# A change to a kernel

A Trainium2 kernel in Tile. Each change is traced through the code before it is run; then its result is given, and at the end why.

## The inputs

From the reference program:

~~~python
D_MODEL = 1024
BATCH = 1
SEQ = 256
DEPTH = 4
CTX_LEN = 256
GRID_W = 64
N_MIXERS = 3
N_SGU_LAYERS = (DEPTH + 2) // 3
N_RWKV_LAYERS = (DEPTH + 1) // 3
N_MLA_LAYERS = DEPTH // 3
RMS_EPS = 1e-6
SGU_WIDTH = 2 * D_MODEL
SGU_CHUNK = 128
SGU_GROUPS = 8
SGU_GROUP_W = SGU_WIDTH // SGU_GROUPS
RWKV_HEAD = 64
RWKV_WIDTH = D_MODEL
RWKV_HEADS = RWKV_WIDTH // RWKV_HEAD
RWKV_DECAY_LORA = 64
RWKV_ICLR_LORA = 64
RWKV_LN_EPS = 64e-5
RWKV_N_LERP = 6
MLA_HEADS = 16
MLA_NOPE = 128
MLA_ROPE = 64
MLA_QK_DIM = MLA_NOPE + MLA_ROPE
MLA_VDIM = 128
MLA_Q_RANK = 768
MLA_KV_RANK = 256
MLA_WIDTH = MLA_HEADS * MLA_VDIM
MLA_QBLOCK = 128
MLA_SCALE = MLA_QK_DIM ** -0.5
ROPE_BASE = 10000.0
ROPE_FREQS_PER_AXIS = MLA_ROPE // 4
kernel_name = 'hybrid_sgu_rwkv7_mla_dit_trunk'
~~~

The reference program's inputs, by name, type and shape:

~~~text
x: float32 [1, 256, 1024]
c: float32 [1, 1024]
ctx: float32 [1, 256, 1024]
c_ctx: float32 [1024]
ada_w: float32 [4, 1024, 3072]
ada_b: float32 [4, 3072]
sgu_w_in: float32 [2, 1024, 6144]
sgu_gain: float32 [2, 2048]
sgu_w_s: float32 [2, 8, 128, 128]
sgu_b_s: float32 [2, 8, 128]
sgu_w_out: float32 [2, 2048, 1024]
rwkv_mu: float32 [1, 6, 1024]
rwkv_w_in: float32 [1, 4, 1024, 1024]
rwkv_w_lora1: float32 [1, 2, 1024, 64]
rwkv_w_lora2: float32 [1, 2, 64, 1024]
rwkv_w0: float32 [1, 2, 1024]
rwkv_a_lora1: float32 [1, 2, 1024, 64]
rwkv_a_lora2: float32 [1, 2, 64, 1024]
rwkv_a0: float32 [1, 2, 1024]
rwkv_k_k: float32 [1, 1024]
rwkv_k_a: float32 [1, 1024]
rwkv_r_k: float32 [1, 16, 64]
rwkv_ln_gain: float32 [1, 1024]
rwkv_ln_bias: float32 [1, 1024]
rwkv_w_out: float32 [1, 1024, 1024]
mla_w_in: float32 [1, 1024, 3136]
mla_q_norm: float32 [1, 768]
mla_kv_norm: float32 [1, 256]
mla_w_uq: float32 [1, 768, 3072]
mla_w_ukv: float32 [1, 256, 4096]
mla_qk_gain_q: float32 [1, 192]
mla_qk_gain_k: float32 [1, 192]
mla_w_out: float32 [1, 2048, 1024]
~~~

## The kernel

This version passes the check below. Parts that the changes do not touch are left out, as marked.

~~~python
from contextlib import ExitStack
import numpy as np
import concourse.bass as bass
import concourse.tile as tile
from concourse import mybir
F32 = mybir.dt.float32
F32R = mybir.dt.float32r
AF = mybir.ActivationFunctionType
ALU = mybir.AluOpType
AX = mybir.AxisListType
PSUM = bass.MemoryType.PSUM
D = 1024
KD = 8
T = 512
RMS_EPS = 1e-6
def fm_tiles(w, kb, ob):
    n = w.shape[1] // (ob * 128)
    return np.ascontiguousarray(w.reshape(kb, 128, n, ob * 128).transpose(2, 1, 0, 3).reshape(n, 128, kb * ob * 128))
def tm_tiles(w, kc, nc=512):
    k, n = w.shape
    t = w.reshape(k // (128 * kc), kc, 128, n // nc, nc).transpose(3, 0, 2, 1, 4)
    return np.ascontiguousarray(t.reshape(-1, 128, kc * nc))
def cols(v):
    return v.reshape(-1, 128).T
def layout(inp):
    a = {k: np.asarray(v) for k, v in inp.items()}
    o = {}
# ... lines 28 to 41 stand in the diff
    for c, nm in enumerate("rkvz"):
        o["rw_" + nm] = fm_tiles(a["rwkv_w_in"][0, c], 8, 2)
    o["rw_o"] = fm_tiles(a["rwkv_w_out"][0], 8, 2)
    for nm in "wa":
        o[f"rw_{nm}1"] = fm_tiles(a[f"rwkv_{nm}_lora1"][0].transpose(1, 0, 2).reshape(D, 128), 8, 1)
        o[f"rw_{nm}2"] = a[f"rwkv_{nm}_lora2"][0].reshape(128, D)
    o["rw_vec"] = np.stack([cols(a["rwkv_mu"][0, c]) for c in range(6)]
# ... lines 49 to 52 left out
    o["masks"] = np.tile(np.concatenate([strict, incl], 1), (2, 1))
    o["bd"] = np.kron(np.eye(2, dtype=f), np.ones((64, 64), f))
    w = a["mla_w_in"][0]
    o["ml_cq"] = fm_tiles(w[:, 0:768], 8, 2)
    o["ml_ckv"] = fm_tiles(w[:, 768:1024], 8, 2)
    wr = w[:, 1024:1088]
    o["ml_kr"] = fm_tiles(np.concatenate([wr, wr], 1), 8, 1)
# ... lines 60 to 70 stand in the diff
    ti = np.arange(256)
    inv = (10000.0 ** (-np.arange(16, dtype=f) / f(16))).astype(f)
    ang = np.concatenate([(ti // 64).astype(f)[:, None] * inv, (ti % 64).astype(f)[:, None] * inv], 1)
    o["rope"] = np.stack([np.tile(fn(ang).astype(f).T, (4, 1)) for fn in (np.cos, np.sin)], 1)
    sw = np.zeros((64, 64), f)
    sw[np.arange(32) + 32, np.arange(32)] = -1.0
    sw[np.arange(32), np.arange(32) + 32] = 1.0
    o["swap"] = np.kron(np.eye(2, dtype=f), sw)
    o["ident"] = np.eye(128, dtype=f)
    o["sel2"] = (np.arange(128)[:, None] % 32 == np.arange(2)[None, :]).astype(f)
    return {k: np.ascontiguousarray(v) for k, v in o.items()}
def body(tc, I, out, upto=4, dbg=None):
# ... lines 83 to 92 stand in the diff
            return env["a"].tile(list(shape), dtype, tag="b", name=name, bufs=env["nb"])
        return env["a"].tile(list(shape), dtype, tag="a", name=name, bufs=env["na"])
# ... lines 95 to 108 stand in the diff
        t = const.tile(list(shape), F32, name=name)
        nc.sync.dma_start(out=t, in_=src)
        return t
    cond = load("cond", I["cond"], [128, KD, 2])
    xT = const.tile([128, KD, T], F32, name="xT")
    for k in range(KD):
        nc.sync.dma_start(out=xT[:, k, :], in_=I["xT"][:, k, :])
    ident = load("ident", I["ident"], [128, 128])
    sel2 = load("sel2", I["sel2"], [128, 2])
    ada_b = load("ada_b", I["ada_b"], [128, 4, 24])
    ones = const.tile([128, 128], F32, name="ones")
    nc.gpsimd.memset(ones, 1.0)
    eps = const.tile([128, 1], F32, name="eps")
    nc.gpsimd.memset(eps, RMS_EPS)
    def wload(src, n=2048):
# ... lines 124 to 131 stand in the diff
    scp = const.tile([128, KD, 32], F32, name="scp")
    nc.gpsimd.memset(scp, 0.0)
    th = small("th", [128, KD, 2])
    S.activation(th, cond, AF.Tanh, scale=0.5)
# ... lines 136 to 148 stand in the diff
                for kk in range(4):
                    k = h * 4 + kk
                    PE.matmul(pm[32 * kk:32 * kk + 32, :], scp[:, k, :], raws[h][:, kk * 512:(kk + 1) * 512],
                              start=(h == 0), stop=(h == 1), tile_position=(0, 32 * kk))
            m4 = at("m4")
            V.tensor_copy(m4, pm)
# ... lines 155 to 173 stand in the diff
        return [(c, max(t0, 256 * c), 256 * c + 256) for c in range(2) if 256 * c + 256 > t0]
# ... lines 175 to 184 stand in the diff
        r = norm_rstd(t0)
        for k in range(KD):
            h = at("h")
            V.tensor_tensor(h[:, t0:T], xT[:, k, t0:T], r[:, t0:T], ALU.mult)
            for c, a, b in segs(t0):
                S.activation(h[:, a:b], h[:, a:b], AF.Identity, scale=m[:, 8 + k, c:c + 1], bias=m[:, k, c:c + 1])
            split(h[:, t0:T], hs[k][:, :, t0:T])
    def pair(name, n=T):
        return env["a"].tile([128, 2, n], F32R, tag="p" if n == T else "a", name=name, bufs=env["npair"] if n == T else env["na"])
# ... lines 194 to 196 left out
    def mm3(p, whi, wlo, x, start, stop):
        if x.shape[2] == 256:
            PE.matmul(p, whi, x, start=start, stop=False)
            PE.matmul(p[:, 0:256], wlo, x[:, 0], start=False, stop=stop)
        else:
            PE.matmul(p, whi, x[:, 0], start=start, stop=False)
            PE.matmul(p, whi, x[:, 1], start=False, stop=False)
            PE.matmul(p, wlo, x[:, 0], start=False, stop=stop)
    def both(p, n, name="pb"):
        t = at(name, shape=(128, n))
        S.copy(t, p[:, 0:n])
# ... lines 208 to 222 stand in the diff
                                           in1=xT[:, o, t0:T], op0=ALU.mult, op1=ALU.add)
            else:
                for c, a, b in segs(t0):
                    V.scalar_tensor_tensor(out=xT[:, o, a:b], in0=p[:, a:b], scalar=m[:, 16 + o, c:c + 1],
                                           in1=xT[:, o, a:b], op0=ALU.mult, op1=ALU.add)
            if sq:
                sq_add(o, t0)
            if done:
                done(o)
    def sgu(j, m, t0, done=None):
        n = T - t0
        tbs = list(range(t0 // 128, 4))
        hs = [pair("hp") for _ in range(KD)]
        gain = load(f"sgu_gain{j}", I[f"sgu_gain{j}"], [128, 16])
        ws = env["a"].tile([128, 8, 128], F32, tag="ws", name="ws")
        nc.sync.dma_start(out=ws, in_=I[f"sgu_ws{j}"])
        bs = env["a"].tile([128, 8, 128], F32, tag="bs", name="bs")
        nc.sync.dma_start(out=bs, in_=I[f"sgu_bs{j}"])
# ... lines 241 to 247 left out
        for c in range(4):
            pv = {tb: ps("pv") for tb in tbs}
            for half in range(2):
                whi, wlo = wload(I[f"sgu_v{j}"][c * 2 + half])
                for kk in range(4):
                    k = half * 4 + kk
                    for tb in tbs:
                        sl = slice(tb * 128, tb * 128 + 128)
                        ws_ = slice(kk * 512, kk * 512 + 512)
                        PE.matmul(pv[tb], hs[k][:, 0, sl], whi[:, ws_], start=k == 0, stop=False)
                        PE.matmul(pv[tb], hs[k][:, 0, sl], wlo[:, ws_], start=False, stop=False)
                        PE.matmul(pv[tb], hs[k][:, 1, sl], whi[:, ws_], start=False, stop=k == 7)
            for tb in tbs:
                if tb % 2 == 0:
                    v2 = env["a"].tile([128, 2, T], F32, tag="p", name="v", bufs=env["npair"])
                v[c, tb] = v2[:, tb % 2, :]
                S.activation(v[c, tb], pv[tb], AF.Gelu_apprx_tanh)
                sq = at("vsq")
                S.activation(sq, v[c, tb], AF.Square, accum_out=ss[:, tb, c:c + 1])
        rs = const.tile([128, 4], F32, tag="rs", name="rs")
        V.tensor_reduce(out=rs[:, t0 // 128:], in_=ss[:, t0 // 128:, :], op=ALU.add, axis=AX.X)
        rsqrt_bc(rs[:, t0 // 128:], rs[:, t0 // 128:], 1.0 / 2048, eps)
        for c in range(4):
            for tb in tbs:
                V.tensor_scalar(v[c, tb], v[c, tb], rs[:, tb:tb + 1], None, ALU.mult)
        sT = []
        nb = n // 128
        for g in range(8):
            pu, pz = [], []
            for nm, dst in (("u", pu), ("z", pz)):
                whi, wlo = wload(I[f"sgu_{nm}{j}"][g])
                for b in range(2):
                    p = ps("p" + nm)
                    for k in range(KD):
                        sl = slice(k * 256 + b * 128, k * 256 + b * 128 + 128)
                        mm3(p, whi[:, sl], wlo[:, sl], hs[k][:, :, t0:T], k == 0, k == 7)
                    dst.append(both(p, 256, nm) if n == 256 else p)
            for b in range(2):
# ... lines 286 to 291 left out
                tz, gu, mx = at("tz", shape=(128, n)), at("gu", shape=(128, n)), at("mx", shape=(128, n))
# ... lines 293 to 295 left out
                V.tensor_tensor(gu, gu, tz, ALU.mult)
                V.scalar_tensor_tensor(out=mx.rearrange("p (c q) -> p c q", c=nb),
                                       in0=pm[:, 0:n].rearrange("p (c q) -> p c q", c=nb), scalar=gh[:, q:q + 1],
                                       in1=bh[:, g, None, :].to_broadcast([128, nb, 128]), op0=ALU.mult, op1=ALU.add)
                V.tensor_tensor(mx, mx, gu, ALU.mult)
# ... lines 301 to 307 stand in the diff
        masks = load("masks", I["masks"], [128, 128])
        bd = load("bd", I["bd"], [128, 128])
        bdm = const.tile([128, 128], F32, name="bdm")
        V.tensor_scalar(bdm, bd, 1.0 / 64, None, ALU.mult)
        half = const.tile([128, 5, 8], F32, name="half")
        V.tensor_scalar(half[:, 0:4, :], vec[:, 6:10, :], 0.5, None, ALU.mult)
        V.tensor_scalar(half[:, 4, :], vec[:, 11, :], 0.5, None, ALU.mult)
        kab = const.tile([128, 8], F32, name="kab")
        V.tensor_scalar(kab, half[:, 4, :], -1.0, 1.0, ALU.mult, ALU.add)
        eps12 = const.tile([128, 1], F32, name="eps12")
        nc.gpsimd.memset(eps12, 1e-12)
# ... lines 319 to 332 stand in the diff
                p = hx.tile([128, 2, 258], F32, tag="hp", name="hp", bufs=8)
                nc.gpsimd.memset(p[:, :, 0:258:257], 0.0)
                t = at("t")
                V.tensor_tensor(t, xT[:, k, :], rstd, ALU.mult)
                for c in range(2):
                    S.activation(p[:, c, 1:257], t[:, c * 256:(c + 1) * 256], AF.Identity, scale=m[:, 8 + k, c:c + 1], bias=m[:, k, c:c + 1])
# ... lines 339 to 353 left out
            def proj(src, ob, n, xs, evac):
                for o in range(n):
                    if o % ob == 0:
                        hi, lo = wload(src[o // ob], 1024 * ob)
                    p = ps("pj")
                    for k in range(KD):
# ... lines 360 to 366 stand in the diff
                def f(o, p):
                    t = hx.tile([128, T], F32, tag="ev", name="ev", bufs=4)
                    if nm == "z":
                        S.activation(t, p, AF.Tanh, scale=0.5)
                        V.scalar_tensor_tensor(out=t, in0=t, scalar=1.0, in1=p, op0=ALU.add, op1=ALU.mult)
                    else:
                        S.copy(t, p)
                    spill[nm, o] = dp.tile([128, T], F32, name=f"{nm}{o}")
                    nc.sync.dma_start(out=spill[nm, o], in_=t)
                return f
            for c, nm in ((1, "k"), (0, "r"), (2, "v"), (3, "z")):
                proj(I["rw_" + nm], 2, 8, lerp(c), keep(nm))
# ... lines 379 to 385 stand in the diff
        nc.gpsimd.memset(cmask, 1.0)
        nc.gpsimd.memset(cmask[:, :, 0:1], 0.0)
        Pt = [st(f"P{i}", [128, 8, 65], 1) for i in range(2)]
        for p in Pt:
            nc.gpsimd.memset(p[:, :, 0:1], 1.0)
        Xb = [st(f"X{i}", [128, 32, 64], 1) for i in range(1)]
# ... lines 392 to 399 left out
        NF, NU = 15, 28
        def features(g, f, pr):
# ... lines 402 to 411 left out
            ko, ro, vo = fetch("k", o), fetch("r", o), fetch("v", o)
            kk = st("f", [128, T], NF)
            S.activation(kk, ko, AF.Identity, scale=vec[:, 10, o:o + 1])
            sq = st("f", [128, T], NF)
# ... lines 416 to 421 left out
            for n in range(2):
# ... lines 423 to 456 left out
                else:
                    vr = st("f", [128, T], NF)
                    S.copy(seg(vr), rev(vo, 1))
                    f["v"][lane] = vr
            V.tensor_tensor(seg(kd[0]), seg(kd[0]), rev(kd[1], 1), ALU.add)
# ... lines 462 to 468 stand in the diff
            EA, ER, BK, UV, H0 = sc
            lanes = [pr, 2 + pr]
            for i2 in range(4):
                ER[pr, i2] = st("u", [128, 2, 2, 2, 64], NU)
                UV[pr, i2] = st("u", [128, 2, 2, 2, 64], NU)
                pv = ps("pv")
# ... lines 475 to 477 left out
                for ii in range(2):
                    i = i2 * 2 + ii
                    ts = slice(i * 64, i * 64 + 64)
                    for n, l in enumerate(lanes):
                        for kind in range(2):
                            for h in range(2):
                                hs, os_ = slice(64 * h, 64 * h + 64), slice(64 - 64 * h, 128 - 64 * h)
                                src = f["BK"[kind]][l]
                                PE.matmul(pe5[h][(hs, os_)[kind], ii, n], src[hs, ts], f["AR"][l][hs, i, :, :], start=True, stop=True)
                        for h in range(2):
                            hs, os_ = slice(64 * h, 64 * h + 64), slice(64 - 64 * h, 128 - 64 * h)
# ... lines 489 to 499 left out
            for i4 in range(2):
                pt = [ps("pbk") for h in range(2)]
                pt4 = [p.rearrange("p (i n k) -> p i n k", i=4, n=2) for p in pt]
                for ii in range(4):
                    ts = slice((i4 * 4 + ii) * 64, (i4 * 4 + ii) * 64 + 64)
                    for n, l in enumerate(lanes):
                        for kind in range(2):
                            for h in range(2):
                                hs, os_ = slice(64 * h, 64 * h + 64), slice(64 - 64 * h, 128 - 64 * h)
# ... lines 509 to 514 left out
                for ii in range(4):
                    i = i4 * 4 + ii
                    for n, l in enumerate(lanes):
                        for h in range(2):
                            hs, os_ = slice(64 * h, 64 * h + 64), slice(64 - 64 * h, 128 - 64 * h)
# ... lines 520 to 522 left out
        def inverse(g, EA):
# ... lines 524 to 531 left out
            dg = Tm.rearrange("p t s -> p (t s)")[:, 0:1024:33]
# ... lines 533 to 570 left out
        def chain(g, f, sc, X):
# ... lines 572 to 574 left out
            for i in range(8):
                i2, ii = i // 2, i % 2
                for pr in range(2):
# ... lines 578 to 580 left out
                    p2 = lambda nm: ps(nm)[:, 0:128].rearrange("p (n v) -> p n v", n=2)
# ... lines 582 to 607 left out
                    py = [ps("py")[:, 0:64] for n in range(2)]
# ... lines 609 to 611 left out
                    for n, l, h, hs in heads:
                        PE.matmul(py[n][hs], uv[:, h, ii, n], er[:, h, ii, n], start=s0 is None, stop=True)
                    for n, l in enumerate(lanes):
                        S.copy(Y[:, l, i * 64:i * 64 + 64], py[n])
                    if i < 7:
                        Sst[pr] = Sn
            return Y
# ... lines 619 to 632 stand in the diff
                rsqrt_bc(sq, pq, 1.0, epsln)
                V.tensor_tensor(y, y, sq, ALU.mult)
                S.activation(y, y, AF.Identity, scale=vec[:, 13, o:o + 1], bias=vec[:, 14, o:o + 1])
                V.tensor_tensor(y, y, f["bonus"][pr], ALU.add)
# ... lines 637 to 639 left out
        for g in range(4):
            f = {"AR": [None] * 4, "B": [None] * 4, "K": [None] * 4, "PC": st("PC", [128, 4, 8], 2), "bonus": [None] * 2, "v": [None] * 4}
            sc = ([st("EA", [128, 32, 64], 2) for h in range(2)], {}, {}, {}, {})
# ... lines 643 to 646 left out
            Y = chain(g, f, sc, X)
            finish(g, f, Y)
        sstack.close()
        with phase("1o", 6, 8):
            for o in range(KD):
                t = at("s")
# ... lines 653 to 665 stand in the diff
            nc.sync.dma_start(out=rope, in_=I["rope"])
            swap = tl("swap", [128, 128], 1)
            nc.sync.dma_start(out=swap, in_=I["swap"])
# ... lines 669 to 857 stand in the diff
            store(k)
    ctx.close()
def kernel(**inputs):
    import concourse.bacc as _bacc
# ... lines 862 to 873 left out
~~~

## The check

Each version is built for the chip and then run in the instruction-level simulator with its race detector on. The run must end, and the outputs must be finite and agree with the reference within bounds. A version can fail by a data race, a semaphore race, a deadlock, NaN or inf, wrong values, a read of memory that it has not written, or a refusal by the build. The simulator fills memory that was never written with NaN and refuses most reads of bytes that still belong to an earlier tile. Tile gives a tile its slot at its first write; tiles of one tag take their slots in the order in which the code first writes them, while other ready work may be reordered; a deadlock over slots is found when the kernel is built. The race detector takes semaphore waits and drains, with what follows from them, as order. Queue order serves between TensorE's matmuls and transposes, except in the row-tile case below; on another engine it does not order a compute instruction's write after an earlier compute instruction's read, whatever the distance. It also counts as data races, when nothing orders them, two engines on one PSUM bank and 32-partition quadrant, reads included; two matmuls from different row tiles of one tiling mode into one bank and quadrant; and two Pool instructions in which different Q7 cores both read or both write the same 16 partitions, the cores being counted from each operand's start partition. A wait on an engine's compute instruction covers its earlier compute instructions. Most reads of SBUF or PSUM bytes last written under another tensor's name are refused, padding included.

## Change 1, to the kernel above

~~~diff
--- before.py
+++ after.py
@@ -28,14 +28,16 @@
     f = np.float32
     o["xT"] = np.concatenate([a["ctx"][0], a["x"][0]], 0).T.reshape(KD, 128, T).transpose(1, 0, 2)
     o["cond"] = np.stack([cols(a["c_ctx"]), cols(a["c"][0])], -1)
-    o["ada_w"] = a["ada_w"].reshape(4, KD, 128, 6, 512).transpose(0, 3, 2, 1, 4).reshape(4, 6, 128, KD * 512)
+    o["ada_w0"] = a["ada_w"][0].reshape(KD, 128, 6, 512).transpose(2, 1, 0, 3).reshape(6, 128, KD * 512)
+    o["ada_wT"] = a["ada_w"][1:4].transpose(0, 2, 1).reshape(3, 12, 2, 128, D).transpose(0, 1, 3, 2, 4).reshape(3, 12, 128, 2 * D)
+    o["condr"] = np.stack([a["c_ctx"], a["c"][0]])[None]
     o["ada_b"] = np.stack([cols(a["ada_b"][i]) for i in range(4)], 1)
     for j in range(2):
         w = a["sgu_w_in"][j]
         o[f"sgu_u{j}"] = fm_tiles(w[:, 0:2048], 8, 2)
         o[f"sgu_v{j}"] = tm_tiles(w[:, 2048:4096], 4)
         o[f"sgu_z{j}"] = fm_tiles(w[:, 4096:6144], 8, 2)
-        o[f"sgu_o{j}"] = fm_tiles(a["sgu_w_out"][j], 16, 1)
+        o[f"sgu_o{j}"] = np.concatenate([fm_tiles(a["sgu_w_out"][j][i * D:(i + 1) * D], 8, 2) for i in range(2)])
         o[f"sgu_gain{j}"] = cols(a["sgu_gain"][j])
         o[f"sgu_ws{j}"] = a["sgu_w_s"][j].transpose(2, 0, 1)
         o[f"sgu_bs{j}"] = np.broadcast_to(a["sgu_b_s"][j][None], (128, 8, 128))
@@ -60,11 +62,11 @@
     o["ml_z"] = fm_tiles(w[:, 1088:3136], 8, 2)
     uq = a["mla_w_uq"][0].reshape(768, 16, 192)
     o["ml_qn"] = fm_tiles(np.ascontiguousarray(uq[:, :, 0:128]).reshape(768, 2048), 6, 2)
-    o["ml_qr"] = fm_tiles(np.ascontiguousarray(uq[:, :, 128:192]).reshape(768, 1024), 6, 2)
+    qr = fm_tiles(np.ascontiguousarray(uq[:, :, 128:192]).reshape(768, 1024), 6, 1)
     ukv = a["mla_w_ukv"][0].reshape(256, 16, 256)
-    o["ml_kv"] = np.concatenate([fm_tiles(np.ascontiguousarray(ukv[:, :, 0:128]).reshape(256, 2048), 2, 4),
-                                 tm_tiles(np.ascontiguousarray(ukv[:, :, 128:256]).reshape(256, 2048), 2)], 2)
-    o["ml_o"] = fm_tiles(a["mla_w_out"][0], 16, 1)
+    o["ml_kv"] = np.concatenate([fm_tiles(np.ascontiguousarray(ukv[:, :, 0:128]).reshape(256, 2048), 2, 2),
+                                 tm_tiles(np.ascontiguousarray(ukv[:, :, 128:256]).reshape(256, 2048), 2, 256), qr], 2)
+    o["ml_o"] = np.concatenate([fm_tiles(a["mla_w_out"][0][i * D:(i + 1) * D], 8, 2) for i in range(2)])
     gq, gk = a["mla_qk_gain_q"][0], a["mla_qk_gain_k"][0]
     o["ml_vec"] = np.concatenate([cols(a["mla_q_norm"][0]), cols(a["mla_kv_norm"][0])]
                                  + [np.stack([g[0:128], np.tile(g[128:192], 2)], 1) for g in (gq, gk)], 1)
@@ -83,10 +85,20 @@
     nc = tc.nc
     ctx = ExitStack()
     const = ctx.enter_context(tc.tile_pool(name="const", bufs=1))
-    pp = ctx.enter_context(tc.tile_pool(name="ps", bufs=8, space=PSUM))
     V, S, PE = nc.vector, nc.scalar, nc.tensor
-    def ps(name):
-        return pp.tile([128, 512], F32, tag="ps", name=name)
+    def ps(name, tag=None):
+        tag = tag or env["ps"][0][0]
+        return env["pp"].tile([128, 512], F32, tag=tag, name=name, bufs=dict(env["ps"])[tag])
+    def pool(stack, name, **kw):
+        return stack.enter_context(tc.tile_pool(name=name, bufs=1, reuse_waits="tile", **kw))
+    def act_set(name):
+        tc.keep_in_program_order(S.preload_act_table_set(name))
+    def interleave(*flows):
+        flows = [iter(f) for f in flows]
+        while flows:
+            for f in list(flows):
+                if next(f, flows) is flows:
+                    flows.remove(f)
     env = {}
     def at(name, dtype=F32, shape=(128, 512)):
         if shape[1] <= 256 and env["nb"]:
@@ -95,14 +107,15 @@
     def small(name, shape, dtype=F32):
         return const.tile(list(shape), dtype, name=name)
     class phase:
-        def __init__(self, name, na, npair, raw=3, nb=0):
-            self.name, self.na, self.npair, self.raw = name, na, npair, raw
-            env["nb"] = nb
+        def __init__(self, name, na, npair, raw=3, nb=0, psum=(("ps", 8),)):
+            self.name = name
+            self.set = {"na": na, "npair": npair, "raw": raw, "nb": nb, "ps": psum}
         def __enter__(self):
             self.stack = ExitStack()
-            env["w"] = self.stack.enter_context(tc.tile_pool(name="w" + self.name, bufs=2))
-            env["a"] = self.stack.enter_context(tc.tile_pool(name="a" + self.name, bufs=1))
-            env["na"], env["npair"], env["raw"] = self.na, self.npair, self.raw
+            env.update(self.set)
+            env["w"] = pool(self.stack, "w" + self.name)
+            env["a"] = pool(self.stack, "a" + self.name)
+            env["pp"] = pool(self.stack, "p" + self.name, space=PSUM)
         def __exit__(self, *e):
             self.stack.close()
     def load(name, src, shape):
@@ -124,8 +137,8 @@
         wp = env["w"]
         raw = wp.tile([128, 2048], F32, tag="raw", name="raw", bufs=env["raw"])
         nc.sync.dma_start(out=raw[:, :n], in_=src)
-        hi = wp.tile([128, 2048], F32R, tag="hi", name="hi")
-        lo = wp.tile([128, 2048], F32R, tag="lo", name="lo")
+        hi = wp.tile([128, 2048], F32R, tag="hi", name="hi", bufs=2)
+        lo = wp.tile([128, 2048], F32R, tag="lo", name="lo", bufs=2)
         S.copy(hi[:, :n], raw[:, :n])
         V.tensor_tensor(lo[:, :n], raw[:, :n], hi[:, :n], ALU.subtract)
         return hi, lo
@@ -136,13 +149,13 @@
     V.scalar_tensor_tensor(out=th, in0=th, scalar=1.0, in1=cond, op0=ALU.add, op1=ALU.mult)
     V.tensor_scalar(scp[:, :, 0:2], th, 0.5, None, ALU.mult)
     mods = [const.tile([128, 24, 2], F32, name=f"mod{i}") for i in range(4)]
-    def ada(i):
+    def ada_first(chunks):
         pt = ps("adaT")
-        for n in range(6):
+        for n in chunks:
             raws = []
             for h in range(2):
                 raw = env["w"].tile([128, 2048], F32, tag="raw", name="raw", bufs=env["raw"])
-                nc.sync.dma_start(out=raw, in_=I["ada_w"][i, n, :, h * 2048:(h + 1) * 2048])
+                nc.sync.dma_start(out=raw, in_=I["ada_w0"][n, :, h * 2048:(h + 1) * 2048])
                 raws.append(raw)
             pm = ps("adap")
             for h in range(2):
@@ -155,19 +168,45 @@
             for q in range(4):
                 f = n * 4 + q
                 PE.matmul(pt[:, 2 * f:2 * f + 2], m4[:, q * 128:(q + 1) * 128], sel2, start=True, stop=True)
-        m = mods[i]
-        for c in range(2):
-            V.tensor_tensor(m[:, :, c], pt[:, 0:48].rearrange("p (f c) -> p f c", c=2)[:, :, c], ada_b[:, i, :], ALU.add)
-        V.tensor_scalar(m[:, 8:16, :], m[:, 8:16, :], 1.0, None, ALU.add)
-        return m
-    state = {"acc": None}
+            f = slice(n * 4, n * 4 + 4)
+            for c in range(2):
+                V.tensor_tensor(mods[0][:, f, c], pt[:, 0:48].rearrange("p (f c) -> p f c", c=2)[:, f, c], ada_b[:, 0, f], ALU.add)
+            if n in (2, 3):
+                V.tensor_scalar(mods[0][:, f, :], mods[0][:, f, :], 1.0, None, ALU.add)
+    def ada_rest():
+        with ExitStack() as stack:
+            p = pool(stack, "ada")
+            scb = p.tile([128, 2, D], F32, name="scb")
+            t = p.tile([128, 2, D], F32, tag="raw", name="t", bufs=2)
+            nc.sync.dma_start(out=scb, in_=I["condr"].to_broadcast([128, 2, D]))
+            S.activation(t, scb, AF.Tanh, scale=0.5)
+            V.scalar_tensor_tensor(out=t, in0=t, scalar=1.0, in1=scb, op0=ALU.add, op1=ALU.mult)
+            V.tensor_scalar(scb, t, 0.5, None, ALU.mult)
+            junk = p.tile([128, D], F32, name="junk")
+            for i in range(1, 4):
+                m = mods[i]
+                for t in range(12):
+                    raw = p.tile([128, 2, D], F32, tag="raw", name="adaw", bufs=2)
+                    nc.sync.dma_start(out=raw, in_=I["ada_wT"][i - 1, t].rearrange("p (f k) -> p f k", f=2))
+                    for f in range(2):
+                        for c in range(2):
+                            if c or (i < 3 and (i < 2 or t < 8)):
+                                V.scalar_tensor_tensor(out=junk, in0=raw[:, f, :], scalar=1.0, in1=scb[:, c, :], op0=ALU.mult,
+                                                       op1=ALU.mult, accum_out=m[:, t * 2 + f, c:c + 1])
+                    yield
+                for c in range(2):
+                    n = 24 if c or i < 2 else 16 if i < 3 else 0
+                    if n:
+                        V.tensor_tensor(m[:, 0:n, c], m[:, 0:n, c], ada_b[:, i, 0:n], ALU.add)
+                        V.tensor_scalar(m[:, 8:16, c], m[:, 8:16, c], 1.0, None, ALU.add)
+    accp = pool(ctx, "acc")
+    state = {"acc": accp.tile([128, T], F32, name="acc")}
     def sq_add(k, t0):
         n = T - t0
         if k == 0:
-            state["acc"] = at("acc")
             S.activation(state["acc"][:, t0:T], xT[:, k, t0:T], AF.Square)
         else:
-            sq = at("sq")
+            sq = accp.tile([128, T], F32, tag="sq", name="sq", bufs=2)
             S.activation(sq[:, t0:T], xT[:, k, t0:T], AF.Square)
             V.tensor_tensor(state["acc"][:, t0:T], state["acc"][:, t0:T], sq[:, t0:T], ALU.add)
     def segs(t0):
@@ -175,10 +214,10 @@
     def rsqrt_bc(dst, src, scale, bias):
         S.activation(dst, src, AF.Ln, scale=scale, bias=bias)
         S.activation(dst, dst, AF.Exp, scale=-0.5)
-    def norm_rstd(t0):
+    def norm_rstd(t0, r=None):
         p = ps("ssq")
         PE.matmul(p[:, t0:T], ones, state["acc"][:, t0:T], start=True, stop=True)
-        r = at("rstd")
+        r = at("rstd") if r is None else r
         rsqrt_bc(r[:, t0:T], p[:, t0:T], 1.0 / D, eps)
         return r
     def norm_mod(m, t0, hs):
@@ -208,15 +247,14 @@
         if n == 256:
             V.tensor_tensor(t, t, p[:, 256:512], ALU.add)
         return t
-    def out_proj(src, kb, sT, m, t0, sq=True, done=None):
-        ob = 16 // kb
+    def out_proj(src, sT, m, t0, sq=True, done=None):
         for o in range(KD):
             p = ps("op")
-            if o % ob == 0:
-                hi, lo = wload(src[o // ob])
-            for k in range(kb):
-                sl = slice((k * ob + o % ob) * 128, (k * ob + o % ob + 1) * 128)
-                mm3(p, hi[:, sl], lo[:, sl], sT[k], k == 0, k == kb - 1)
+            if o % 2 == 0:
+                hi, lo = wload(src[o // 2])
+            for k in range(8):
+                sl = slice((k * 2 + o % 2) * 128, (k * 2 + o % 2 + 1) * 128)
+                mm3(p, hi[:, sl], lo[:, sl], sT[k], k == 0, k == 7)
             if t0:
                 for c in range(2):
                     V.scalar_tensor_tensor(out=xT[:, o, t0:T], in0=p[:, c * 256:c * 256 + 256], scalar=m[:, 16 + o, 1:2],
@@ -301,7 +339,10 @@
                 s = pair("s", n)
                 split(mx, s)
                 sT.append(s)
-        out_proj(I[f"sgu_o{j}"], 16, sT, m, t0, sq=j == 0, done=done)
+            if g % 4 == 3:
+                last = g == 7
+                out_proj(I[f"sgu_o{j}"][4 * (g // 4):4 * (g // 4) + 4], sT, m, t0, sq=last and j == 0, done=done if last else None)
+                sT = []
     KAPPA2 = 0.5 * float(np.exp(-0.5))
     def rwkv(m):
         vec = load("rw_vec", I["rw_vec"], [128, 15, 8])
@@ -319,14 +360,14 @@
         epsln = const.tile([128, 1], F32, name="epsln")
         nc.gpsimd.memset(epsln, 64e-5)
         lstack = ExitStack()
-        lp = lstack.enter_context(tc.tile_pool(name="rkv", bufs=1, side="right"))
+        lp = pool(lstack, "rkv", side="right")
         wl = lp.tile([128, T], F32, name="wl")
         al = lp.tile([128, T], F32, name="al")
         dp = lstack.enter_context(tc.tile_pool(name="dram", bufs=1, space=bass.MemoryType.DRAM))
         spill = {}
         hstack = ExitStack()
         with phase("1", 5, 16):
-            hx = hstack.enter_context(tc.tile_pool(name="hx", bufs=1, side="right"))
+            hx = pool(hstack, "hx", side="right")
             hp, xx = [], []
             rstd = norm_rstd(0)
             for k in range(KD):
@@ -360,7 +401,6 @@
                         sl = slice((k * ob + o % ob) * 128, (k * ob + o % ob + 1) * 128)
                         mm3(p, hi[:, sl], lo[:, sl], xs[k], k == 0, k == KD - 1)
                     evac(o, p)
-            ada(2)
             proj(I["rw_w1"], 1, 1, lerp(4), lambda o, p: S.activation(wl, p, AF.Tanh))
             proj(I["rw_a1"], 1, 1, lerp(5), lambda o, p: S.copy(al, p))
             def keep(nm):
@@ -379,7 +419,9 @@
             hstack.close()
         sT = [None] * KD
         sstack = ExitStack()
-        sp = sstack.enter_context(tc.tile_pool(name="scan", bufs=1))
+        sp = pool(sstack, "scan")
+        env["ps"] = (("ps", 8),)
+        env["pp"] = pool(sstack, "pscan", space=PSUM)
         def st(tag, shape, bufs, dtype=F32):
             return sp.tile(list(shape), dtype, tag=tag, name=tag, bufs=bufs)
         cmask = st("cmask", [128, 8, 64], 1)
@@ -462,7 +504,7 @@
             V.scalar_tensor_tensor(out=kd[0], in0=kd[0], scalar=vec[:, 12, o:o + 1], in1=ro, op0=ALU.mult, op1=ALU.mult)
             p = ps("bon")
             PE.matmul(p, bd, kd[0], start=True, stop=True)
-            b = st("bonus", [128, T], 4)
+            b = st("bonus", [128, T], 2)
             V.tensor_tensor(b, p, vo, ALU.mult)
             f["bonus"][pr] = b
         def scores(f, sc, pr):
@@ -619,14 +661,14 @@
         def finish(g, f, Y):
             for pr in range(2):
                 o = g * 2 + pr
-                z = st("fin", [128, T], 4)
+                z = st("fin", [128, T], 3)
                 nc.sync.dma_start(out=z, in_=spill["z", o])
-                y = st("fin", [128, T], 4)
+                y = st("fin", [128, T], 3)
                 V.tensor_tensor(seg(y), seg(Y[:, pr, :]), rev(Y[:, 2 + pr, :], 1), ALU.add)
                 pm = ps("pmean")
                 PE.matmul(pm, bdm, y, start=True, stop=True)
                 V.tensor_tensor(y, y, pm, ALU.subtract)
-                sq = st("fin", [128, T], 4)
+                sq = st("fin", [128, T], 3)
                 S.activation(sq, y, AF.Square)
                 pq = ps("pvar")
                 PE.matmul(pq, bdm, sq, start=True, stop=True)
@@ -653,13 +695,14 @@
                 nc.sync.dma_start(out=t, in_=spill["s", o])
                 sT[o] = pair("s")
                 split(t, sT[o])
-            out_proj(I["rw_o"], 8, sT, m, 0)
+            out_proj(I["rw_o"], sT, m, 0)
         lstack.close()
     def mla(m):
-        with phase("2", 6, 1, 2, 17):
+        with phase("2", 0, 0, 2, psum=(("pA", 4), ("pB", 4))):
             ep = env["a"]
             def tl(tag, shape, bufs, dtype=F32):
                 return ep.tile(list(shape), dtype, tag=tag, name=tag, bufs=bufs)
+            q256 = [128, 256]
             vec = tl("vec", [128, 12], 1)
             nc.sync.dma_start(out=vec, in_=I["ml_vec"])
             rope = tl("rope", [128, 2, 256], 1)
@@ -669,189 +712,222 @@
             lsc = tl("lsc", [128, 1], 1)
             nc.gpsimd.memset(lsc, float(-0.5 * np.log(192.0)))
             X = slice(256, 512)
-            hs = [[tl("hs", [128, 2, 256], 24, F32R) for _ in range(KD)] for c in range(2)]
-            hx = hs[1]
-            r = norm_rstd(0)
+            hs = [[None] * KD for c in range(2)]
+            r = norm_rstd(0, tl("lt", [128, T], 3))
+            act_set("exp_and_others")
             for k in range(KD):
-                h = at("h")
+                h = tl("lt", [128, T], 3)
                 V.tensor_tensor(h, xT[:, k, :], r, ALU.mult)
-                for c, a, b in segs(0):
+                for c, a, b in segs(0)[::-1]:
+                    hs[c][k] = tl("hx" if c else "s", [128, 2, 256], 8 if c else 16, F32R)
                     S.activation(h[:, a:b], h[:, a:b], AF.Identity, scale=m[:, 8 + k, c:c + 1], bias=m[:, k, c:c + 1])
                     split(h[:, a:b], hs[c][k])
-            def fm2(w, ob, o):
-                t = at("fm2")
-                for c in range(2):
-                    p = ps("fm")
-                    for k in range(KD):
-                        sl = slice((k * ob + o) * 128, (k * ob + o + 1) * 128)
-                        mm3(p, w[0][:, sl], w[1][:, sl], hs[c][k], k == 0, k == KD - 1)
-                    tc_ = t[:, c * 256:c * 256 + 256]
-                    S.copy(tc_, p[:, 0:256])
-                    V.tensor_tensor(tc_, tc_, p[:, 256:512], ALU.add)
-                return t
-            def fm(w, ob, o, xs, n):
-                p = ps("fm")
+            hx = hs[1]
+            def mm256(w, ob, o, xs, dst):
+                p = ps("fm", "pA")
                 for k, x in enumerate(xs):
                     sl = slice((k * ob + o) * 128, (k * ob + o + 1) * 128)
                     mm3(p, w[0][:, sl], w[1][:, sl], x, k == 0, k == len(xs) - 1)
-                return both(p, n, "fm")
-            def latent(blocks, g0, width, n):
+                S.copy(dst, p[:, 0:256])
+                V.tensor_tensor(dst, dst, p[:, 256:512], ALU.add)
+            def latent(blocks, g0, width, n, tag):
                 acc = None
                 for b in blocks:
-                    sq = at("lsq", shape=(128, n))
+                    sq = tl("lt", [128, T], 3)[:, 0:n]
                     S.activation(sq, b, AF.Square)
                     if acc is None:
                         acc = sq
                     else:
                         V.tensor_tensor(acc, acc, sq, ALU.add)
-                p = ps("lss")
+                p = ps("lss", "pB")
                 PE.matmul(p[:, 0:n], ones, acc, start=True, stop=True)
-                r = at("lr", shape=(128, n))
+                r = tl("e", [128, T], 2)[:, 0:n]
                 rsqrt_bc(r, p[:, 0:n], 1.0 / width, eps)
                 res = []
                 for i, b in enumerate(blocks):
                     V.scalar_tensor_tensor(out=b, in0=b, scalar=vec[:, g0 + i:g0 + i + 1], in1=r, op0=ALU.mult, op1=ALU.mult)
-                    x = tl("lat%d" % n, [128, 2, n], len(blocks), F32R)
+                    x = tl(tag, [128, 2, n], len(blocks), F32R)
                     split(b, x)
                     res.append(x)
                 return res
+            zs = []
+            for t in range(8):
+                w = wload(I["ml_z"][t])
+                for o in range(2):
+                    z = tl("z", q256, 16)
+                    mm256(w, 2, o, hx, z)
+                    tz = tl("t1", q256, 5)
+                    S.activation(tz, z, AF.Tanh, scale=0.5)
+                    V.scalar_tensor_tensor(out=z, in0=tz, scalar=1.0, in1=z, op0=ALU.add, op1=ALU.mult)
+                    zs.append(z)
+            act_set("natural_log_exp_and_others")
+            cq = []
+            for t in range(3):
+                w = wload(I["ml_cq"][t])
+                for o in range(2):
+                    if o == 0:
+                        cv = tl("v", [128, 2, 256], 4)
+                    cq.append(cv[:, o])
+                    mm256(w, 2, o, hx, cq[-1])
             w = wload(I["ml_ckv"][0])
-            ckv = latent([fm2(w, 2, o) for o in range(2)], 6, 256, T)
+            ckv = []
+            for o in range(2):
+                ckv.append(tl("s", [128, T], 16))
+                for c in range(2):
+                    mm256(w, 2, o, hs[c], ckv[-1][:, c * 256:c * 256 + 256])
             w = wload(I["ml_kr"][0], 1024)
-            kr = fm2(w, 1, 0)
-            krs = tl("krs", [128, T], 1)
-            S.activation(krs, kr, AF.Square)
+            kr = tl("s", [128, T], 16)
+            for c in range(2):
+                mm256(w, 1, 0, hs[c], kr[:, c * 256:c * 256 + 256])
+            cq = latent(cq, 0, 768, 256, "cq")
+            ckv = latent(ckv, 6, 256, T, "ckv")
+            krs = tl("krs", [64, T], 1)
+            S.activation(krs, kr[0:64], AF.Square)
             krg = tl("krg", [128, T], 1)
             S.activation(krg, kr, AF.Identity, scale=vec[:, 11:12])
             def rotate(dst, src):
-                p = ps("sw")
+                p = ps("sw", "pA")
                 PE.matmul(p[:, 0:256], swap, src, start=True, stop=True)
-                t = at("rot", shape=(128, 256))
+                t = tl("t1", q256, 5)
                 V.tensor_tensor(t, p[:, 0:256], rope[:, 1], ALU.mult)
                 V.tensor_tensor(dst, src, rope[:, 0], ALU.mult)
                 V.tensor_tensor(dst, dst, t, ALU.add)
-            krr = at("krr", shape=(128, 256))
+            krr = tl("t1", q256, 5)
             rotate(krr, krg[:, X])
             V.tensor_copy(krg[:, X], krr)
-            cq = []
-            for t in range(3):
-                w = wload(I["ml_cq"][t])
-                cq += [fm(w, 2, o, hx, 256) for o in range(2)]
-            cq = latent(cq, 0, 768, 256)
-            sT = []
-            for c in range(4):
-                w = wload(I["ml_kv"][c])
-                vv = []
+            def project(g, d):
+                w = wload(I["ml_kv"][g], 1792)
+                kss, d["kn"], kraw = [], [], []
+                d["krh"] = tl("hx", [128, T], 8)
+                for hh in range(2):
+                    p = ps("kn", "pA")
+                    for k in range(2):
+                        sl = slice(k * 256 + hh * 128, k * 256 + hh * 128 + 128)
+                        mm3(p, w[0][:, sl], w[1][:, sl], ckv[k], k == 0, k == 1)
+                    t = tl("hx", [128, T], 8)
+                    S.copy(t, p)
+                    sq = tl("lt", [128, T], 3)
+                    S.activation(sq, t, AF.Square)
+                    V.tensor_tensor(sq[0:64], sq[0:64], krs, ALU.add)
+                    p = ps("kss", "pA")
+                    PE.matmul(p, ones, sq, start=True, stop=True)
+                    kss.append(p)
+                    kraw.append(t)
+                    yield
+                d["v"] = []
                 for tb in range(4):
-                    p = ps("pv")
+                    if tb % 2 == 0:
+                        p = ps("pv", "pA")
+                        t = tl("v", [128, 2, 256], 4)
                     for k in range(2):
-                        sl, ws = slice(tb * 128, tb * 128 + 128), slice(1024 + k * 512, 1536 + k * 512)
-                        PE.matmul(p, ckv[k][:, 0, sl], w[0][:, ws], start=k == 0, stop=False)
-                        PE.matmul(p, ckv[k][:, 0, sl], w[1][:, ws], start=False, stop=False)
-                        PE.matmul(p, ckv[k][:, 1, sl], w[0][:, ws], start=False, stop=k == 1)
-                    t = tl("v", [128, 512], 5)
-                    S.copy(t, p)
-                    vv.append(t)
-                kn, krh = [], []
-                for hh in range(4):
-                    hf = slice(64 * (hh % 2), 64 * (hh % 2) + 64)
-                    p = ps("kn")
-                    for k in range(2):
-                        sl = slice(k * 512 + hh * 128, k * 512 + hh * 128 + 128)
-                        mm3(p, w[0][:, sl], w[1][:, sl], ckv[k], k == 0, k == 1)
-                    sq = at("ksq")
-                    S.activation(sq, p, AF.Square)
-                    V.tensor_tensor(sq[0:64], sq[0:64], krs[0:64], ALU.add)
-                    p2 = ps("kss")
-                    PE.matmul(p2, ones, sq, start=True, stop=True)
-                    r = at("kr")
-                    rsqrt_bc(r, p2, 1.0 / 192, eps)
-                    t = tl("kn", [128, T], 5)
-                    V.scalar_tensor_tensor(out=t, in0=p, scalar=vec[:, 10:11], in1=r, op0=ALU.mult, op1=ALU.mult)
-                    kn.append(t)
-                    if hh % 2 == 0:
-                        krh.append(tl("krh", [128, T], 3))
-                    V.tensor_tensor(krh[-1][hf], krg[hf], r[hf], ALU.mult)
-                wr = wload(I["ml_qr"][c], 1536)
-                qr, qo, qrs = [], [], []
-                for i in range(2):
-                    t = fm(wr, 2, i, cq, 256)
-                    sq = at("qrs", shape=(128, 256))
+                        sl, ws = slice(tb * 128, tb * 128 + 128), slice(512 + k * 256, 768 + k * 256)
+                        pp_ = p[:, (tb % 2) * 256:(tb % 2) * 256 + 256]
+                        PE.matmul(pp_, ckv[k][:, 0, sl], w[0][:, ws], start=k == 0, stop=False)
+                        PE.matmul(pp_, ckv[k][:, 0, sl], w[1][:, ws], start=False, stop=False)
+                        PE.matmul(pp_, ckv[k][:, 1, sl], w[0][:, ws], start=False, stop=k == 1)
+                    if tb % 2:
+                        S.copy(t.rearrange("p a b -> p (a b)"), p)
+                        yield
+                    d["v"].append(t[:, tb % 2])
+                for hh in range(2):
+                    hf = slice(64 * hh, 64 * hh + 64)
+                    r = tl("lt", [128, T], 3)
+                    rsqrt_bc(r, kss[hh], 1.0 / 192, eps)
+                    V.scalar_tensor_tensor(out=kraw[hh], in0=kraw[hh], scalar=vec[:, 10:11], in1=r, op0=ALU.mult, op1=ALU.mult)
+                    d["kn"].append(kraw[hh])
+                    V.tensor_tensor(d["krh"][hf], krg[hf], r[hf], ALU.mult)
+                    yield
+                qo, ro, qrs = tl("qo", q256, 2), tl("qr", q256, 2), tl("t1", q256, 5)
+                wq = (w[0][:, 1024:1792], w[1][:, 1024:1792])
+                mm256(wq, 1, 0, cq, qo)
+                S.activation(qrs, qo, AF.Square)
+                S.activation(qo, qo, AF.Identity, scale=vec[:, 9:10])
+                yield
+                rotate(ro, qo)
+                d["qo"], d["qr"], d["qn"] = qo, ro, []
+                yield
+                w = wload(I["ml_qn"][g], 1536)
+                pq = ps("qss", "pA")
+                for hh in range(2):
+                    hf = slice(64 * hh, 64 * hh + 64)
+                    t = tl("qn", q256, 4)
+                    mm256(w, 2, hh, cq, t)
+                    sq = tl("t1", q256, 5)
                     S.activation(sq, t, AF.Square)
-                    S.activation(t, t, AF.Identity, scale=vec[:, 9:10])
-                    ro = at("qro", shape=(128, 256))
-                    rotate(ro, t)
-                    qr.append(ro)
-                    qo.append(t)
-                    qrs.append(sq)
-                qn = []
-                pq = ps("qss")
-                for hh in range(4):
-                    hf = slice(64 * (hh % 2), 64 * (hh % 2) + 64)
-                    if hh % 2 == 0:
-                        w = wload(I["ml_qn"][c * 2 + hh // 2], 1536)
-                    t = fm(w, 2, hh % 2, cq, 256)
-                    sq = at("qsq", shape=(128, 256))
-                    S.activation(sq, t, AF.Square)
-                    V.tensor_tensor(sq[hf], sq[hf], qrs[hh // 2][hf], ALU.add)
+                    V.tensor_tensor(sq[hf], sq[hf], qrs[hf], ALU.add)
                     for qb in range(2):
                         PE.matmul(pq[:, hh * 2 + qb:hh * 2 + qb + 1], sq[:, qb * 128:qb * 128 + 128], ones[:, 0:1], start=True, stop=True)
                     S.activation(t, t, AF.Identity, scale=vec[:, 8:9])
-                    qn.append(t)
-                rq = tl("rq", [128, 8], 2)
-                S.activation(rq, pq[:, 0:8], AF.Ln, scale=1.0 / 192, bias=eps)
+                    d["qn"].append(t)
+                    yield
+                rq = tl("rq", [128, 4], 2)
+                S.activation(rq, pq[:, 0:4], AF.Ln, scale=1.0 / 192, bias=eps)
                 S.activation(rq, rq, AF.Exp, scale=-0.5, bias=lsc)
-                for hh in range(4):
-                    hf = slice(64 * (hh % 2), 64 * (hh % 2) + 64)
-                    if hh % 2 == 0:
-                        w = wload(I["ml_z"][c * 2 + hh // 2])
-                    z = fm(w, 2, hh % 2, hx, 256)
-                    tz = at("tz", shape=(128, 256))
-                    S.activation(tz, z, AF.Tanh, scale=0.5)
-                    V.scalar_tensor_tensor(out=z, in0=tz, scalar=1.0, in1=z, op0=ALU.add, op1=ALU.mult)
+                d["rq"] = rq
+                yield
+            sT = []
+            def attend(g, d):
+                rq = d["rq"]
+                for hh in range(2):
+                    hf = slice(64 * hh, 64 * hh + 64)
                     pT = tl("pT", [128, 4, 256], 2)
+                    pt = []
                     for qb in range(2):
                         qs = slice(qb * 128, qb * 128 + 128)
                         j = hh * 2 + qb
-                        p = ps("sc")
-                        PE.matmul(p, qn[hh][:, qs], kn[hh], start=True, stop=False)
-                        PE.matmul(p[:, 0:256], qo[hh // 2][hf, qs], krh[hh // 2][hf, 0:256], start=False, stop=False)
-                        PE.matmul(p[:, 256:512], qr[hh // 2][hf, qs], krh[hh // 2][hf, 256:512], start=False, stop=True)
+                        p = ps("sc", "pB")
+                        PE.matmul(p, d["qn"][hh][:, qs], d["kn"][hh], start=True, stop=False)
+                        PE.matmul(p[:, 0:256], d["qo"][hf, qs], d["krh"][hf, 0:256], start=False, stop=False)
+                        PE.matmul(p[:, 256:512], d["qr"][hf, qs], d["krh"][hf, 256:512], start=False, stop=True)
                         sm = tl("sm", [128, 4], 4)
                         V.tensor_reduce(out=sm[:, 0:1], in_=p, op=ALU.max, axis=AX.X)
                         V.scalar_tensor_tensor(out=sm[:, 1:2], in0=sm[:, 0:1], scalar=-1.0, in1=rq[:, j:j + 1], op0=ALU.mult, op1=ALU.mult)
-                        e = at("e")
+                        e = tl("e", [128, T], 2)
                         S.activation(e, p, AF.Exp, scale=rq[:, j:j + 1], bias=sm[:, 1:2], accum_out=sm[:, 2:3])
                         V.reciprocal(sm[:, 3:4], sm[:, 2:3])
-                        dg = at("dg", shape=(128, 128))
+                        dg = tl("dg", [128, 128], 3)
                         V.tensor_scalar(dg, ident, sm[:, 3:4], None, ALU.mult)
-                        pt = ps("pT")
+                        pt.append((e, dg, qs))
+                        yield
+                    for e, dg, qs in pt:
+                        p = ps("pT", "pB")
                         for kb in range(4):
-                            PE.matmul(pt[:, kb * 128:kb * 128 + 128], e[:, kb * 128:kb * 128 + 128], dg, start=True, stop=True)
-                        S.copy(pT[:, :, qs], pt.rearrange("p (k q) -> p k q", k=4))
-                    po = ps("po")
+                            PE.matmul(p[:, kb * 128:kb * 128 + 128], e[:, kb * 128:kb * 128 + 128], dg, start=True, stop=True)
+                        S.copy(pT[:, :, qs], p.rearrange("p (k q) -> p k q", k=4))
+                        yield
+                    po = ps("po", "pB")
                     for kb in range(4):
-                        PE.matmul(po[:, 0:256], vv[kb][:, hh * 128:hh * 128 + 128], pT[:, kb, :], start=kb == 0, stop=kb == 3)
+                        PE.matmul(po[:, 0:256], d["v"][kb][:, hh * 128:hh * 128 + 128], pT[:, kb, :], start=kb == 0, stop=kb == 3)
+                    z = zs[g * 2 + hh]
                     V.scalar_tensor_tensor(out=z, in0=z, scalar=0.5, in1=po[:, 0:256], op0=ALU.mult, op1=ALU.mult)
-                    s = tl("hs", [128, 2, 256], 24, F32R)
+                    s = tl("s", [128, 2, 256], 16, F32R)
                     split(z, s)
                     sT.append(s)
-            ada(3)
-            out_proj(I["ml_o"], 16, sT, m, 256)
+                    yield
+            nxt = {}
+            interleave(project(0, nxt))
+            for g in range(8):
+                cur, nxt = nxt, {}
+                interleave(attend(g, cur), project(g + 1, nxt) if g < 7 else ())
+            act_set("natural_log_exp_and_others")
+            out_proj(I["ml_o"][0:4], sT[0:8], m, 256, sq=False)
+            out_proj(I["ml_o"][4:8], sT[8:16], m, 256)
     def store(o):
         nc.sync.dma_start(out=out[:, o, :], in_=xT[:, o, T - out.shape[2]:T])
-    with phase("0", 8, 26):
+    with phase("0", 4, 20, 2):
         for k in range(KD):
             sq_add(k, 0)
-        ada(0)
+        ada_first((0, 2, 1, 3))
         sgu(0, mods[0], 0)
-        ada(1)
+        ada_first((4, 5))
+        for _ in ada_rest():
+            pass
     if upto >= 1:
         rwkv(mods[1])
     if upto >= 2:
         mla(mods[2])
     if upto >= 3:
-        with phase("3", 30, 12):
+        with phase("3", 24, 12):
             sgu(1, mods[3], 256, done=store)
     else:
         for k in range(KD):
~~~

### Trace

1. The hunks, in order.
 - Layout: `ada_w` becomes `ada_w0` and `ada_wT`, plus `condr`. `sgu_o` and `ml_o` become two stacked K halves. `ml_kv` packs K, V and the rope query.
 - Helpers: `ps` takes a tag, and pools are per phase with `reuse_waits="tile"`. `act_set` and `interleave` are added. `phase` holds its settings in a dict.
 - `wload`: explicit `bufs=2` for `hi` and `lo`.
 - Modulation: `ada(i)` splits into `ada_first(chunks)` for `mods[0]` and `ada_rest()` for `mods[1..3]`.
 - `acc` and `sq` move to pool `acc`; `norm_rstd` takes `r`.
 - `out_proj` always uses 8 K blocks; sgu calls it at g=3 and g=7.
 - rwkv: pools change, `ada(2)` is removed, `bonus` goes to 2 and `fin` to 3.
 - mla: rewritten with tags `hx`, `s`, `lt`, `v`, `t1`, `e`, `pA`, `pB` and interleaved generators.
 - Driver: phase 0 is `(4, 20, 2)`, the order of modulation calls changes, and phase 3 has `na` 24.

2. Layout shapes. `fm_tiles(256x2048, 2, 2)` gives 8 tiles of 512 columns. `tm_tiles(..., 2, 256)` reshapes to (1,2,128,8,256), so 8 tiles of 512. `qr` gives 8 tiles of 768. The sum is 1792, which matches `wload(I["ml_kv"][g], 1792)`. The slices `k*256+hh*128`, `512+k*256` and `1024:1792` land on those parts. Each half of `ml_o` or `sgu_o` has n = 1024/256 = 4 tiles of 2048, and `src[o // 2]` runs 0..3. The indices agree.

3. Pair slots in phase 0, with 20 buffers of tag `p`. `hs` takes 8 and `v` takes 8, leaving 4. Groups 0 and 1 add 4 `s` pairs, reaching 20; chunk 0 of `v` (2 tiles) can then go. Group 2 fills back to 20. Group 3, b=0 asks for a 21st: does it lock? If chunk c serves groups 2c and 2c+1, as 512 columns over groups of 256 imply, the last readers of chunk 1 are the mixing matmuls of group 3, b=1. The printed dataflow gives them no need of the b=0 `s` pair, and PSUM has 8 slots for the 4 `pu`/`pz` tiles and two `pm`. TensorE can go on and free two pairs. The mixing lines themselves are left out. Groups 4 to 7 get pairs as the first `out_proj` finishes with its 8. No cycle shows.

4. `out_proj` twice. The first call adds into `xT` while groups 4 to 7 are still to come. These read `hs[k]`, not `xT`, so the sum of the halves is right. `sq=last and j == 0` keeps the squares for the final value.

5. The modulation of layer 0. `ada_first` writes, for chunk n, only `f = slice(n * 4, n * 4 + 4)`:
 - n=0: columns 0..3; n=1: 4..7;
 - n=2: 8..11; n=3: 12..15, both with the added 1.0;
 - n=4: 16..19; n=5: 20..23.

 The driver calls `ada_first((0, 2, 1, 3))`, then `sgu(0, mods[0], 0)`, then `ada_first((4, 5))`. After the first call, columns 0..15 of `mods[0]` are written. `norm_mod` reads `m[:, k]` and `m[:, 8 + k]`, k to 7, so its reads are covered.

6. Are columns 16..23 read before they are written? Inside `sgu`, at g=3, `out_proj(..., m, t0, ...)` runs with t0=0 and takes the branch `scalar=m[:, 16 + o, c:c + 1]`. For o=0 that is column 16, for o=3 column 19, for o=7 column 23, each for c=0 and c=1. All of these belong to chunks 4 and 5.

7. Could something else write them earlier? `mods` come from `const.tile` with no memset. `ada_rest` writes only `mods[1]` to `mods[3]`. The old `ada(0)` wrote all 24 columns before `sgu`; it is gone. `ada_first` appears in the driver only, and the printed part of `sgu` contains no call that would run it in between. Could scheduling move the later write ahead? Dependencies follow traced order, so a read traced first makes the later write a write-after-read: it waits for the read. The tile already has its slot from the first chunk, so nothing stops the read at slot assignment. The read therefore meets bytes that no instruction has written, on every schedule. This is a failure, first met at g=3 of layer 0.

8. `ada_rest`. For `mods[2]`, c=0 receives t<8, columns 0..15, and the bias uses n=16; mla's `out_proj` with t0=256 reads `1:2` only. For `mods[3]`, c=0 is skipped, and `segs(256)` yields only c=1. The deliberate omissions there are consistent with their readers.

9. mla slots.
 - `s` (16): 8 `hs[0]`, 2 latents, `kr`, later 16 outputs, with all earlier ones finished by then.
 - `hx` (8): the inputs, then 3 per project, at most 6 for two projects in flight.
 - `v`: 2 per project against 4; `qn`: 2 against 4; `qo`, `qr`, `rq`: 1 against 2.
 - `pA` (4): two `kss` banks stay live while `pv` uses the two released by the `kn` copies.
 - `pB` (4): `sc`, `pT` and `po` drain in turn.

 Two groups sharing a `pv` bank run one after the other, and the Trainium skill's PSUM page says `first_mm` clears bits, not data, so the finished left half survives the right half's start.

10. Space in phase 0. Against the old total, `raw` loses 8 KiB, `a` loses 8 and `p` loses 24. The `ada` pool adds 28 (8 + 16 + 4) and pool `acc` adds 6. The net is about 6 KiB smaller, so no refusal follows from this.

11. Weighing. The slot counts close, and the rewritten mla closes on the printed lines. The certain fault is the gate read: columns 16..23 of `mods[0]` are read in layer 0 before `ada_first((4, 5))` writes them. The consequence would be NaN in `xT` if the read were let through, but the cause, met first, is a read of never-written memory. The forecast is a failure of that kind.

Verdict before the run: it reads memory that it has not written, or goes out of bounds (chance of passing: 4 in 100).

### Result

The version read memory that it had not written, or went out of bounds.

~~~text
RuntimeError: Attempt to read data for sbuf tensor mod0_85 (id: 15) accessed memory that's uninitialized
~~~

## Trying a fix

Steps 6 and 7 already found this: `mod0_85` is `mods[0]`, whose gate columns 16..23 are unwritten at g=3 of layer 0. The repair places `ada_first((4, 5))` before `sgu`. The driver is the place, because both calls keep their chunks and neither runs inside the group loop.

~~~diff
--- before.py
+++ after.py
@@ -919,6 +919,6 @@
             sq_add(k, 0)
         ada_first((0, 2, 1, 3))
+        ada_first((4, 5))
         sgu(0, mods[0], 0)
-        ada_first((4, 5))
         for _ in ada_rest():
             pass
~~~

All 24 columns of `mods[0]` are written before `sgu` is traced, so both calls of `out_proj` read written gates. No slot count or space total changes: two `raw` tiles and one `adaT` bank serve each call as before. The risk is a second fault that the stop in layer 0 hid, in `ada_rest`, the pools of rwkv or the rewritten mla; the printed counts there close, so a pass is likelier than not. Chance of passing: 80 in 100.

The patched version passed the check.

The run confirms the order: with both `ada_first` calls ahead of `sgu`, all 24 columns are filled before any gate read, and no second fault shows; the patched version was not run on a chip. The patch cures the fault. It gives up the place that the change gave chunks 4 and 5, behind the whole of `sgu`. That place could not be kept, since both calls of `out_proj` inside `sgu` read the gates, the one at g=7 included. In program order their weight loads now stand ahead of all of `sgu`. By the code they could also go inside `sgu`, before the g=3 `out_proj`.

## Why change 1 failed

The rule comes from the check: a VectorE read of SBUF bytes that no instruction has written, such as the gate read here, is refused. A write traced after that read cannot supply it, since it waits for that read. Before the change, `ada(0)` filled the whole tile ahead of `sgu`, which protected the gate reads.

On a chip the gate would be whatever those bytes held, so `xT` would be wrong; by the code this is real harm (not run).

The trace in hindsight. The cause is the right one. Steps 5 to 7 decided it and hold. Recounted, step 10 holds: 8 + 8 + 24 = 40 KiB given up against 28 + 6 = 34 added, a net of 6 KiB less. Step 3 rested partly on the mixing lines that are left out, and said so. The failing run stopped in the simulator, so it had passed the build, where a deadlock over slots is found; that already answers the lock that step 3 asked about. The patched version keeps the same 20 pair slots, the same mla tags and the same two `out_proj` calls, which settles the doubts of steps 3, 4, 8 and 9 for the simulator. The trace named no second fault, and the passing run shows none.

To carry over. When one initialisation is split so that a part of a tile is filled later, list the columns each part writes and place every reader between them, including a reader that the same change moves earlier, as `out_proj` at g=3 here.
